# A change to a kernel

A Trainium2 kernel in raw Bass. Each change is traced through the code before it is run; then its result is given, and at the end why.

## The inputs

From the reference program:

~~~python
D_MODEL = 1024
BATCH = 1
SEQ = 256
DEPTH = 2
CHUNK = 64
Q_BLOCK = 128
ROPE_THETA = 500000.0
NORM_EPS = 1e-6
N_MIXERS = 2
DA_HEADS = 8
DA_HEAD_DIM = D_MODEL // (2 * DA_HEADS)
DA_ROT = DA_HEAD_DIM // 4
MLA_HEADS = 16
MLA_Q_RANK = 384
MLA_KV_RANK = 256
MLA_NOPE = 64
MLA_ROPE = 32
MLA_V = 64
FFN_HIDDEN = 2816
CONV_WIDTH = 3
N_DA_LAYERS = (DEPTH + N_MIXERS - 1) // N_MIXERS
N_MLA_LAYERS = DEPTH // N_MIXERS
N_CONV_LAYERS = (DEPTH + N_MIXERS - 1) // N_MIXERS
N_ATTN_LAYERS = DEPTH // N_MIXERS
N_HEADS = 16
N_KV_HEADS = 4
HEAD_DIM = D_MODEL // N_HEADS
GROUP = N_HEADS // N_KV_HEADS
WINDOW = 128
BLOCK = 128
NEG_INF = -1e30
N_BUCKETS = 32
MAX_DISTANCE = 128
PEER_HEADS = 8
N_KEYS = 128
N_EXPERTS = N_KEYS * N_KEYS
PEER_TOPK = 16
QUERY_DIM = 256
SUB_DIM = QUERY_DIM // 2
PEER_CHUNK = 128
RMS_EPS = 1e-6
_drawn_inputs = setup_inputs
def setup_inputs(seed=0):
    out = dict(first_inputs(seed))
    for name, value in second_inputs(seed + 1).items():
        if name != "x":
            out[name + "_2"] = value
    return out
def setup_inputs(seed=0):
    import zlib
    import numpy as np
    out = dict(_drawn_inputs(seed))
    spreads = {}
    factors = {'attn_norm_g': 2.85,
     'ffn_norm_g': 4.421,
     'da_subln_g': 4.836,
     'mla_q_norm_g': 8.0,
     'mla_kv_norm_g': 8.0,
     'ffn_conv_b': 4.578,
     'final_norm_g': 4.127,
     'attn_norm_g_2': 8.0,
     'attn_sink_2': 8.0,
     'rel_bias_2': 8.0,
     'ffn_norm_g_2': 8.0,
     'peer_w_q_2': 3.814,
     'peer_subkeys_2': 3.816,
     'peer_u_2': 4.225,
     'peer_v_2': 3.794,
     'final_norm_g_2': 2.879}
    for name, (base, spread) in spreads.items():
        noise = np.random.default_rng([zlib.crc32(name.encode()), seed]).standard_normal(out[name].shape)
        drawn = base * np.exp(spread * noise) if base else spread * noise
        out[name] = __import__('jax').numpy.asarray(drawn.astype(out[name].dtype))
    for name, factor in factors.items():
        out[name] = (out[name] * factor).astype(out[name].dtype)
    return out
~~~

## The kernel

This version passes the check below. Parts that the changes do not touch are left out, as marked.

~~~python
from contextlib import ExitStack
import numpy as np
import concourse.bass as bass
from concourse import mybir
ALU = mybir.AluOpType
ACT = mybir.ActivationFunctionType
AX = mybir.AxisListType
F32 = mybir.dt.float32
F32R = mybir.dt.float32r
U32 = mybir.dt.uint32
P = 128
T = 256
TT = T // P
D = 1024
KD = D // P
EPS = 1e-6
FFN = 2816
FT = FFN // P
DA_H, DA_DH, DA_ROT = 8, 64, 16
LAMBDA_INIT = 0.8 - 0.6 * float(np.exp(-0.3 * 0))
MLA_H, MLA_QR, MLA_KR, MLA_NOPE, MLA_ROPE, MLA_V = 16, 384, 256, 64, 32, 64
MLA_DQK = MLA_NOPE + MLA_ROPE
MLA_IN = MLA_QR + MLA_KR + MLA_ROPE
GQA_H, GQA_KV, GQA_DH = 16, 4, 64
# ... lines 25 to 28 left out
BLK = 1024
RING = 4
def rope_tables(rot):
    inv = (np.float32(500000.0) ** (-np.arange(0, rot, 2, dtype=np.float32) / np.float32(rot))).astype(np.float32)
    ang = np.arange(T, dtype=np.float32)[:, None] * inv[None]
    return np.cos(ang).astype(np.float32), np.sin(ang).astype(np.float32)
def shape_constants():
# ... lines 36 to 40 left out
    parts = [ident, anti, iota, np.zeros((P, P), np.float32), chunk]
# ... lines 42 to 58 left out
C_IDENT, C_ANTI, C_IOTA, C_MASK = 0, P, 2 * P, 3 * P
C_DCOS = 5 * P
C_DSIN = C_DCOS + TT * DA_ROT // 2
C_MCOS = C_DSIN + TT * DA_ROT // 2
C_MSIN = C_MCOS + TT * MLA_ROPE // 2
C_ALL = C_MSIN + TT * MLA_ROPE // 2
# ... lines 65 to 84 left out
def program(nc, I, consts, hot, out):
# ... lines 86 to 126 left out
        B = plan[f"peer{layer}"][0]
        return B + i if i < LEAD else B + 2 * i - 1
    def v_block(layer, i):
        B = plan[f"peer{layer}"][0] + LEAD
# ... lines 131 to 133 left out
    with ExitStack() as ctx:
# ... lines 135 to 157 left out
        con = sb("con", [P, C_ALL])
# ... lines 159 to 166 left out
        small = sb("small", [P, 256])
# ... lines 168 to 170 left out
        PS = ctx.enter_context(nc.psum_tensor("PS", [P, 8, 512], F32))
        dtab = nc.dram_tensor("rel_bias_table", [GQA_H, 512], F32, kind="Internal").ap()
        def view(start, *dims):
            n = 1
            for d in dims:
                n *= d
            a = arena[:, start:start + n]
            if len(dims) == 1:
                return a
            names = "abcd"[:len(dims)]
            return a.rearrange("p (" + " ".join(names) + ") -> p " + " ".join(names),
                               **{k: d for k, d in zip(names[1:], dims[1:])})
# ... lines 183 to 185 left out
        mask = con[:, C_MASK:C_MASK + 2 * P]
# ... lines 187 to 196 left out
        def S(name):
            if name not in sems:
                sems[name] = ctx.enter_context(nc.semaphore(name))
            return sems[name]
# ... lines 201 to 216 left out
        lam_sum = small[:, 0:2]
        lamt = small[:, 240:248]
        neg_lam = small[:, 4:5]
        ss = small[:, 8:16]
        rstd = small[:, 16:24]
# ... lines 222 to 233 stand in the diff
        minus1 = small[:, 6:7]
        class Att:
            pass
        da = Att()
        da.name, da.nsub, da.nheads, da.e = "da", 2 * DA_H, DA_H, 2 * DA_DH
        da.scale = DA_DH ** -0.5
        da.nqt, da.nkt, da.rows = DA_H, DA_H, P
# ... lines 241 to 247 stand in the diff
        da.place = lambda s: (s // 2, s // 2, s % 2)
        da.sq = view(19968, TT, D)
        da.hb, da.otmp = view(22528, 4, 384), view(24064, TT, P)
        da.tmp = view(21504, 2, TT, 32, DA_ROT // 2)
        mla = Att()
        mla.name, mla.nsub, mla.nheads, mla.e = "mla", MLA_H, MLA_H, MLA_V
        mla.scale = MLA_DQK ** -0.5
# ... lines 255 to 267 stand in the diff
        mla.tmp = view(23872, 2, TT, MLA_H, MLA_ROPE // 2)
        mla.kpe = view(23872 + 1024, TT, MLA_ROPE)
        mla.ktmp = view(23872 + 1100, 2, TT, MLA_ROPE // 2)
        gqa = Att()
        gqa.name, gqa.nsub, gqa.nheads, gqa.e = "gqa", GQA_H, GQA_H, GQA_DH
        gqa.scale = GQA_DH ** -0.5
        gqa.nqt, gqa.nkt, gqa.rows = GQA_H // 2, GQA_KV, P
        gqkv = view(0, TT, (GQA_H + 2 * GQA_KV) * GQA_DH)
# ... lines 276 to 289 stand in the diff
        for a in (da, mla):
            a.segs = [(0, 0, P), (1, P, T)]
            a.blocks = [(0, 0, 0), (1, 0, P), (1, 1, T)]
        gqa.segs = [(0, 0, T), (1, T, T)]
        gqa.blocks = [(0, 0, 0), (0, 1, P), (1, 0, T), (1, 1, T + P)]
# ... lines 295 to 302 stand in the diff
        skT = view(14336, 16, P)
        sv = view(16384, TT, 16, TOPK)
# ... lines 305 to 335 left out
        aux_at, aux_bank = {}, {}
# ... lines 337 to 339 left out
        def _(pe):
            aux_free = []
            acc_free = {}
            bank_free = {}
# ... lines 344 to 363 left out
            def rows_group(B, G0, per, ncol, k0=0, ex=0):
                pair = 2 * (G0 % 2)
                kc, last = k0, k0 + sum(per) - 1
# ... lines 367 to 448 left out
            def turn(name, src):
                base, kcs = xt[name]
                for j in range((kcs + 1) // 2):
                    ks = [k for k in (2 * j, 2 * j + 1) if k < kcs]
# ... lines 453 to 469 left out
            def attention(a, groups):
# ... lines 471 to 491 left out
                def scores(s):
                    qt, kt, c2 = a.place(s)
                    b = aux((nm, "s", s), [(am, 2 * s + 2)], bank())
                    pe.wait_ge(aq, qt + 1)
                    pe.wait_ge(ak, len(a.kT) * (kt + 1))
# ... lines 497 to 506 left out
                def values(s):
                    pe.wait_ge(ap, s + 1)
                    h = s // 2 if a is da else s
                    if a is da and s % 2 == 0 and h >= 2:
# ... lines 511 to 526 stand in the diff
                    for t in range(TT):
                        i = pe.matmul(PS[:, b, t * T:(t + 1) * T], anti,
                                      gqkv[:, t, (GQA_H + GQA_KV) * GQA_DH:(GQA_H + 2 * GQA_KV) * GQA_DH], start=True, stop=True)
                    i.then_inc(aux_full, 1)
                for s in range(a.nsub + 5):
# ... lines 532 to 535 left out
                    if 0 <= s - 3 < a.nsub:
                        turn_weights(s - 3)
                    if s == 5:
                        for g in groups:
# ... lines 540 to 550 stand in the diff
                gelu_made, a_made = S("gelu_made"), S("a_made")
                h0 = (P - LEAD) * layer - LEAD
                def hidden(i, ex=0, exa=0):
# ... lines 554 to 729 left out
            rows_linear("mla_uq", [([2, 1], 512, 0)] * 3)
            rows_linear("mla_ukv", [([2], 512, 3)] * 4)
# ... lines 732 to 738 stand in the diff
            wide("mla_wo", xh, xl, KD)
            ffn(1, "n3")
# ... lines 741 to 748 left out
            for layer in range(2):
                if layer:
                    norm("n6")
                    rows_linear("gqa_qkv", [([2] * 4, 512, 0)] * 3)
# ... lines 753 to 759 stand in the diff
                    wide("gqa_wo", xh, xl, KD)
                norm("n7" if layer else "n5")
# ... lines 762 to 764 left out
        def _(act):
            cp = nc.scalar
            def split(B, size=BLK, ex=0):
                s = B % RING
                act.wait_ge(raw_in[s], landed[B] + 4 * ex)
                if B >= RING:
                    act.wait_ge(split_used, B - RING + 1 + ex)
                cp.activation(hi[:, s, 0:size], raw[:, s, 0:size], ACT.Copy).then_inc(hi_made, 1)
# ... lines 773 to 787 left out
            def norm(name, gain=None):
# ... lines 789 to 791 left out
                def scale(t):
                    act.wait_ge(S("rstd_made"), 2 * i + t + 1)
                    cp.activation(XS[:, t, 512:D], X[:, t, 512:D], ACT.Copy, scale=rstd[:, t:t + 1]).then_inc(xs_made, 1)
                def root(t):
                    act.wait_ge(ms_made, 2 * i + t + 1)
                    cp.activation(ss[:, 6 + t:7 + t], ss[:, 4 + t:5 + t], ACT.Sqrt).then_inc(rt_made, 1)
# ... lines 798 to 816 left out
            def rows_copy(name, g, G0, size, dst, bank_ex=0, ex=0):
                cp.copy(dst(0), PS[:, 2 * (G0 % 2), 0:size]).then_inc(S("copied_act"), 1)
            def attention(a):
                nm = a.name
                w_all = P * len(a.blocks)
                def soft(s):
# ... lines 823 to 829 left out
                    for t, c, w in a.segs:
                        cp.activation(a.S[:, s, c:c + w], a.S[:, s, c:c + w], ACT.Tanh, scale=-1.0,
                                      bias=nmax[:, s, t:t + 1]).then_inc(S(f"{nm}_tanh_made"), 1)
                def probs(s):
                    act.wait_ge(aux_full, aux_at[(nm, "p", s)])
                    if s >= a.ring:
                        act.wait_ge(S(f"{nm}_values_made"), s - a.ring + 1)
                    cp.activation(a.PT[:, s % a.ring, 0:w_all], PS[:, aux_bank[(nm, "p", s)], 0:w_all], ACT.Square,
# ... lines 838 to 844 stand in the diff
                        if j < a.nkt:
                            act.wait_ge(S(f"{nm}_kT_made"), len(a.kT) * (j + 1))
                        cp.activation(a.qT[0:a.rows, j, :], PS[0:a.rows, aux_bank[(nm, "qk", j)], 0:T], ACT.Copy,
# ... lines 848 to 852 left out
                    if a is da and s % 2 == 0 and 0 <= s - 8 < a.nsub:
                        h = (s - 8) // 2
                        act.wait_ge(S("da_o_read"), 2 * h + 2)
                        for t in range(TT):
                            cp.activation(da.sq[:, t, h * a.e:(h + 1) * a.e], da.O[:, t, h * a.e:(h + 1) * a.e], ACT.Square,
                                          accum_out=sst[:, t * DA_H + h:t * DA_H + h + 1]).then_inc(S("da_sq_made"), 1)
                    if a is gqa and s == a.nsub:
                        act.wait_ge(S("sink_diff"), 1)
                        cp.activation(sink_e, sink_e, ACT.Tanh).then_inc(S("sink_tanh"), 1)
                    if a is gqa and s == a.nsub + 1:
                        act.wait_ge(S("sink_recip"), 1)
                        cp.activation(sink_e, sink_e, ACT.Square, scale=2.0, bias=minus1).then_inc(S("sink_exp"), 1)
                splits_to(plan[f"{nm}_wo"][0] + AHEAD)
                if a is da:
                    act.wait_ge(S("da_ms_made"), 1)
                    cp.activation(rst_root, sst, ACT.Sqrt).then_inc(S("da_rt_made"), 1)
# ... lines 869 to 874 left out
            act.dma_start(dtab, dsb[0:GQA_H, :]).then_inc(S("table_out"), 16)
            B, G0 = plan["da_qkv"]
# ... lines 877 to 883 stand in the diff
                    for b in range(4):
                        split(B + 4 * (g + 1) + b, BLK, it * 8)
                    qkv_copy(g, it)
# ... lines 887 to 895 left out
            def ffn(layer, nm, gain):
# ... lines 897 to 900 left out
                def conv_a(g, it=0):
                    act.wait_ge(split_used, B + 4 * g + 4 + it * 8)
                    for n in range(4):
                        col = (2 * g + n if n < 2 else FT + 2 * g + n - 2) + it * 4
                        cp.activation(cbuf[:, g % 2, n, :], PS[:, 2 * ((G0 + g) % 2) + n // 2, (n % 2) * T:(n % 2 + 1) * T],
                                      ACT.Identity, scale=pT[:, bass.ds(W + 4 * FT + col, 1)],
                                      bias=pT[:, bass.ds(W + 6 * FT + col, 1)]).then_inc(S("conv_a"), 1)
# ... lines 908 to 935 left out
            def rows_linear(name, groups, dst):
# ... lines 937 to 943 left out
                def copy(g):
                    act.wait_ge(split_used, ends[g])
                    o = dst(0, g)
                    ps = PS[:, 2 * ((G0 + g) % 2), 0:groups[g][1]]
                    cp.copy(o, ps if len(o.shape) == 2 else ps.rearrange("p (a b) -> p a b", b=o.shape[2])).then_inc(S("copied_act"), 1)
# ... lines 949 to 955 left out
            act.wait_ge(S("copied_dve"), tcopies["mla_in"] + 2)
            act.wait_ge(S("copied_act"), tcopies["mla_in"] + 2)
# ... lines 958 to 963 left out
            cp.activation(sst[:, 4:8], sst[:, 0:4], ACT.Sqrt).then_inc(S("mla_rt"), 1)
# ... lines 965 to 970 left out
            for g in range(4):
                if g < 3:
# ... lines 973 to 979 stand in the diff
            splits_to(plan["mla_wo"][0] + 8 + 2)
            ffn(1, "n3", G_FFN + KD)
# ... lines 982 to 985 left out
            for g in range(6):
                if g < 5:
                    splits_to(B + 4 * g + 8)
                if g < 2:
                    act.wait_ge(split_used, B + 4 * g + 4)
                    p = 2 * ((G0 + g) % 2)
                    cp.copy(cvC[:, 4 * g:4 * g + 4, :].rearrange("p (a c) b -> p a (c b)", a=2), PS[:, p:p + 2, :]).then_inc(S("mix_read"), 1)
# ... lines 993 to 997 left out
                else:
                    act.wait_ge(S("mix_y"), g - 3)
                    k = 4 * (g - 4)
                    cp.copy(actH[:, k:k + 4, :], cvY[:, g - 4, :, :]).then_inc(S("mix_hi"), 1)
            splits_to(plan["cout"][0] + 8 + 2)
            def routing(layer):
# ... lines 1004 to 1021 left out
                def lead(j):
                    act.wait_ge(split_used, u_block(layer, j) + 1)
                    cp.activation(lead_row(layer, j), PS[:, j % 4, 0:T], ACT.Gelu).then_inc(S("lead_gelu"), 1)
# ... lines 1025 to 1027 left out
                cp.activation(tv, tv, ACT.Tanh, scale=0.25).then_inc(S("weights_tanh"), 1)
# ... lines 1029 to 1031 left out
                cp.activation(tv, tv, ACT.Square, scale=2.0, bias=minus1).then_inc(S("weights_exp"), 1)
# ... lines 1033 to 1035 left out
                def batch(b):
                    act.wait_ge(aux_full, n0 + b + 1)
                    src = PS[:, 4 + (n0 + b) % 4, :].rearrange("p (t i) -> p t i", t=4)
                    dst = G[:, :, 4 * b:4 * b + 4].rearrange("p i t -> p t i")
                    cp.copy(dst, src).then_inc(S("dense_read"), 1)
# ... lines 1041 to 1045 left out
            def peer(layer):
# ... lines 1047 to 1050 left out
                def gelu(i, exa=0):
                    act.wait_ge(split_used, u_block(layer, i) + 1 + 2 * exa)
                    act.wait_ge(S("a_made"), a0 + i - 1 + exa)
                    cp.activation(gl[:, i % 2, :], PS[:, 6 + i % 2, 0:T], ACT.Gelu).then_inc(S("gelu_made"), 1)
                def lead_high(i, ex=0):
# ... lines 1056 to 1059 left out
                    cp.activation(Ah[:, i % 2, :], g, ACT.Copy).then_inc(S("lead_high"), 1)
# ... lines 1061 to 1082 left out
            norm("n5", G_FFN2)
            act.dma_start(skT, I["peer_subkeys_2"][0]).then_inc(S("keys_in"), 16)
            routing(0)
# ... lines 1086 to 1096 stand in the diff
            norm("n7", G_FFN2 + KD)
            act.dma_start(skT, I["peer_subkeys_2"][1]).then_inc(S("keys_in"), 16)
            routing(1)
# ... lines 1100 to 1106 left out
        def _(dve):
# ... lines 1108 to 1110 left out
            def link(ins):
                chain[0] += 1
                ins.then_inc(step, 1)
                dve.wait_ge(step, chain[0])
            def last(instructions):
                for ins in instructions:
                    chain[0] += 1
                    ins.then_inc(step, 1)
                dve.wait_ge(step, chain[0])
            def split(B, size=BLK, ex=0):
                s = B % RING
                dve.wait_ge(hi_made, made(B) + ex)
                V.tensor_tensor(lo[:, s, 0:size], raw[:, s, 0:size], hi[:, s, 0:size].bitcast(F32),
                                ALU.subtract).then_inc(lo_made, 1)
# ... lines 1125 to 1151 left out
            def turned(name, gain):
                base, kcs = xt[name]
                for k in range(kcs):
                    b = 4 + (aux_at[(name, k // 2)] - 1) % 4
                    dve.wait_ge(xt_hi, base + min(k - k % 2 + 2, kcs))
                    src = PS[:, b, (k % 2) * T:(k % 2 + 1) * T]
# ... lines 1158 to 1164 left out
            def mean(name, t):
                i, adds, j = norms[name]
                dve.wait_ge(sq_made, 4 * i + 2 * t + 2)
                V.tensor_scalar(ss[:, 4 + t:5 + t], ss[:, 2 * t:2 * t + 1], ss[:, 2 * t + 1:2 * t + 2], EPS, ALU.add,
                                ALU.add).then_inc(ms_made, 1)
# ... lines 1170 to 1191 left out
            def add_x(name, B_end, then, gain):
                _, G0 = plan[name]
                for q, (t, w) in enumerate(quarters):
# ... lines 1195 to 1201 left out
                    V.tensor_tensor(X[:, t, w], X[:, t, w], PS[:, 2 * ((G0 + q % 2) % 2) + t, :], ALU.add).then_inc(x_new, 1)
# ... lines 1203 to 1213 left out
            def rope(x1, x2, cos, sin, t1, t2, o1=None, o2=None):
                last([V.tensor_tensor(t1, x1, sin, ALU.mult), V.tensor_tensor(t2, x2, sin, ALU.mult)])
                o1, o2 = (x1 if o1 is None else o1), (x2 if o2 is None else o2)
# ... lines 1217 to 1234 stand in the diff
                    dve.wait_ge(S(f"{nm}_tanh_made"), 2 * s + 2)
                    dve.wait_ge(S(f"{nm}_comp_made"), s + 1)
                    e = a.S[:, s, 0:cols]
                    V.scalar_tensor_tensor(e, e, -1.0, a.hb[:, s % 4, 0:cols], ALU.add, ALU.mult).then_inc(S(f"{nm}_newton"), 1)
                def finish(s):
                    dve.wait_ge(S(f"{nm}_newton"), s + 1)
                    e = a.S[:, s, 0:cols]
# ... lines 1242 to 1253 stand in the diff
                        if j < a.nkt:
                            dve.wait_ge(aux_full, aux_at[(nm, "qk", j)])
                            n = a.rows // len(a.kT)
                            for c in range(len(a.kT)):
                                V.tensor_copy(a.kT[c][c * n:(c + 1) * n, j, :],
                                              PS[c * n:(c + 1) * n, aux_bank[(nm, "qk", j)], T:2 * T]).then_inc(S(f"{nm}_kT_made"), 1)
# ... lines 1260 to 1263 left out
                    if 0 <= s - 2 < a.nsub:
                        finish(s - 2)
                    if a is da and s % 2 == 1 and s >= 7:
# ... lines 1267 to 1273 stand in the diff
                splits_to(plan[f"{nm}_wo"][0] + AHEAD)
                oview = a.O.rearrange("p t (h e) -> p t h e", e=a.e)
                if a is da:
                    dve.wait_ge(S("da_sq_made"), 2 * DA_H)
                    V.tensor_scalar(sst, sst, 1.0 / (2 * DA_DH), EPS, ALU.mult, ALU.add).then_inc(S("da_ms_made"), 1)
                    dve.wait_ge(S("da_rt_made"), 1)
                    link(rsqrt(sst, rst_root, rst, small[:, 240:256]))
                    for t in range(TT):
                        r = rst[:, t * DA_H:(t + 1) * DA_H].unsqueeze(2).to_broadcast([P, DA_H, a.e])
# ... lines 1283 to 1299 stand in the diff
            dve.wait_ge(aux_full, aux_at["params"])
            b = 4 + (aux_at["params"] - 1) % 4
            link(V.tensor_copy(pT[:, :], PS[:, b, 0:N_COLS]))
# ... lines 1303 to 1315 stand in the diff
            exp_small(lam_sum, lamt[:, 0:2], lamt[:, 2:4].bitcast(mybir.dt.int32), lamt[:, 4:6], lamt[:, 6:8])
            link(V.memset(minus1, -1.0))
            link(V.tensor_scalar(sinks, sinks, 0.25, None, ALU.mult))
            link(V.tensor_scalar(neg_sinks, sinks, -1.0, None, ALU.mult))
            link(V.tensor_scalar(subg, subg, 1.0 - LAMBDA_INIT, None, ALU.mult))
# ... lines 1321 to 1346 stand in the diff
            def ffn(layer):
                B, G0 = plan[f"up{layer}"]
# ... lines 1349 to 1359 left out
                def prod_out(g, it=0):
# ... lines 1361 to 1363 left out
                    V.scalar_tensor_tensor(sil[:, g % 2, :], sil[:, g % 2, :], 1.0, gate, ALU.add, ALU.mult).then_inc(S("gate_made"), 1)
# ... lines 1365 to 1394 left out
            def rows_linear(name, groups, dst):
# ... lines 1396 to 1403 left out
                for g in range(len(groups)):
# ... lines 1405 to 1407 left out
                    V.tensor_copy(dst(1, g), PS[:, 2 * ((G0 + g) % 2) + 1, 0:groups[g][1]]).then_inc(S("copied_dve"), 1)
# ... lines 1409 to 1411 left out
            for x, r in ((0, MLA_QR), (2, MLA_KR)):
                V.tensor_scalar(sst[:, x:x + 2], sst[:, x:x + 2], 1.0 / r, EPS, ALU.mult, ALU.add).then_inc(S("mla_ms"), 1)
# ... lines 1414 to 1421 left out
            dve.wait_ge(S("copied_act"), tcopies["mla_in"] + 2)
            R = MLA_ROPE // 2
            c0 = MLA_QR + MLA_KR
            for t in range(TT):
                cos = con[:, C_MCOS + t * R:C_MCOS + (t + 1) * R]
                sin = con[:, C_MSIN + t * R:C_MSIN + (t + 1) * R]
                rope(proj[:, t, c0:c0 + R], proj[:, t, c0 + R:c0 + 2 * R], cos, sin, mla.ktmp[:, 0, t], mla.ktmp[:, 1, t],
                     mla.kpe[:, t, 0:R], mla.kpe[:, t, R:2 * R])
            for t in range(TT):
                link(V.tensor_copy(mk[:, t, :, MLA_NOPE:MLA_DQK], mla.kpe[:, t, :].unsqueeze(1).to_broadcast([P, MLA_H, MLA_ROPE])))
            rows_linear("mla_uq", [([2, 1], 512, 0)] * 3,
# ... lines 1433 to 1444 stand in the diff
            for t in range(TT):
                cos = con[:, C_MCOS + t * R:C_MCOS + (t + 1) * R].unsqueeze(1).to_broadcast([P, MLA_H, R])
                sin = con[:, C_MSIN + t * R:C_MSIN + (t + 1) * R].unsqueeze(1).to_broadcast([P, MLA_H, R])
                rope(mq[:, t, :, MLA_NOPE:MLA_NOPE + R], mq[:, t, :, MLA_NOPE + R:MLA_DQK], cos, sin,
                     mla.tmp[:, 0, t], mla.tmp[:, 1, t])
            dve.wait_ge(S("copied_act"), tcopies["mla_ukv"] + 4)
            dve.wait_ge(S("copied_dve"), tcopies["mla_ukv"] + 4)
            dve.wait_ge(S("mla_v0"), 4)
            dve.wait_ge(S("mla_v1"), 4)
            V.tensor_copy(small[:, 5:6], neg_lam).then_inc(S("mla_rows_ready"), 1)
# ... lines 1455 to 1461 left out
            for g in range(6):
# ... lines 1463 to 1467 left out
                if g in (2, 3):
# ... lines 1469 to 1475 left out
                    ks = range(4 * (g - 2), 4 * (g - 1))
# ... lines 1477 to 1489 left out
            def routing(layer):
# ... lines 1491 to 1531 left out
                V.tensor_tensor(cand2[:, :, :, 0:TOPK], tv, tv[:, :, :, 0:1].to_broadcast([P, TT, PH, TOPK]), ALU.subtract).then_inc(step, 1)
# ... lines 1533 to 1548 left out
                for c in range(2):
# ... lines 1550 to 1556 left out
                    V.tensor_reduce(sel[:, c].rearrange("p t k -> p (t k)"), seltmp[c].rearrange("p g k m -> p (g k) m"),
                                    AX.X, ALU.add).then_inc(S("sel_made"), 1)
# ... lines 1559 to 1561 left out
                V.reciprocal(tv, tv).then_inc(S("weights_recip"), 1)
# ... lines 1563 to 1566 left out
                V.tensor_tensor(sel[:, 2].rearrange("p t (h k) -> p t h k", h=PH), tv,
                                wsum.unsqueeze(3).to_broadcast([P, TT, PH, TOPK]), ALU.mult).then_inc(S("sel_made"), 1)
# ... lines 1569 to 1578 left out
                def batch(b, ex=0):
# ... lines 1580 to 1584 left out
                    for k in range(4):
                        t = 4 * b + k + 4 * ex
                        V.tensor_scalar(oh[:, b % HOTS, 0, k * P:(k + 1) * P], iota, selT[:, 0, bass.ds(t, 1)],
                                        selT[:, 2, bass.ds(t, 1)], ALU.is_equal, ALU.mult).then_inc(hot, 1)
# ... lines 1589 to 1632 left out
            dve.wait_ge(S("copied_act"), tcopies["gqa_qkv"] + 3)
            dve.wait_ge(S("copied_dve"), tcopies["gqa_qkv"] + 3)
            last([V.tensor_copy(kdup[:, t], gqkv[:, t, D:D + GQA_KV * GQA_DH].rearrange("p (g d) -> p g d", d=GQA_DH)
                                .unsqueeze(2).to_broadcast([P, GQA_KV, 2, GQA_DH])) for t in range(TT)])
            V.tensor_copy(small[:, 5:6], neg_lam).then_inc(S("gqa_rows_ready"), 1)
# ... lines 1638 to 1643 left out
        def _(pool):
            def attention(a):
                cols = a.segs[-1][1] + a.segs[-1][2]
                def double(s):
                    pool.wait_ge(S(f"{a.name}_max_made"), 2 * s + 2)
                    nc.gpsimd.tensor_scalar(twice[:, s, :], nmax[:, s, :], 2.0, None, ALU.mult).then_inc(S(f"{a.name}_twice_made"), 1)
                def plus_one(s):
                    pool.wait_ge(S(f"{a.name}_guess_made"), 2 * s + 2)
                    h = a.hb[:, s % 4, 0:cols]
                    nc.gpsimd.tensor_scalar(h, h, 1.0, None, ALU.add).then_inc(S(f"{a.name}_comp_made"), 1)
# ... lines 1654 to 1660 left out
            for layer in range(2):
# ... lines 1662 to 1665 left out
                for n in range(4):
                    w = slice(2 * n, 2 * n + 2)
                    nc.gpsimd.tensor_tensor(xw[:, w, :], xl[:, w, :].bitcast(F32), xh[:, w, :].bitcast(F32),
                                            ALU.add).then_inc(S("x_whole"), 1)
# ... lines 1670 to 1705 left out
        def _(sp):
# ... lines 1707 to 1753 left out
            def ffn(layer):
# ... lines 1755 to 1757 left out
                def group(it):
                    for b in range(4):
# ... lines 1760 to 1763 left out
                        src = w[:, k:k + 4, bass.ds(FFN * (b % 2) + it * T, T)]
# ... lines 1765 to 1837 left out
    arrays, I = {}, {}
# ... lines 1839 to 1846 left out
        I[name] = nc.dram_tensor("in_" + name, a.shape, mybir.dt.from_np(a.dtype), kind="ExternalInput").ap()
# ... lines 1848 to 1855 left out
~~~

## The check

Each version is built for the chip and then run in the instruction-level simulator with its race detector on. The run must end, and the outputs must be finite and agree with the reference within bounds. A version can fail by a data race, a semaphore race, a deadlock, NaN or inf, wrong values, a read of memory that it has not written, or a refusal by the build. The simulator fills memory that was never written with NaN and refuses most reads of bytes that still belong to an earlier tile.

## Change 1, to the kernel above

~~~diff
--- before.py
+++ after.py
@@ -222,12 +222,11 @@
         sinks = small[:, 24:40]
         neg_sinks = small[:, 40:56]
         subg = small[:, 56:57]
-        ones = small[:, 57:58]
         nmax = small[:, 64:96].rearrange("p (s t) -> p s t", t=TT)
         twice = small[:, 96:128].rearrange("p (s t) -> p s t", t=TT)
-        den = small[:, 96:128].rearrange("p (s t) -> p s t", t=TT)
+        den = small[:, 96:128]
         rden = small[:, 128:160].rearrange("p (s t) -> p s t", t=TT)
-        sink_e = small[:, 160:192].rearrange("p (s t) -> p s t", t=TT)
+        sink_e = small[:, 160:192]
         sst = small[:, 192:208]
         rst = small[:, 208:224]
         rst_root = small[:, 64:80]
@@ -241,7 +240,8 @@
         qkv = view(0, TT, 3 * D)
         da.qsrc = lambda t, j: qkv[:, t, j * P:(j + 1) * P]
         da.ksrc = lambda t, j: qkv[:, t, D + j * P:D + (j + 1) * P]
-        da.v = lambda t, h: qkv[:, t, 2 * D + h * P:2 * D + (h + 1) * P]
+        vda = view(24576, TT, DA_H, 2 * DA_DH + 1)
+        da.v = lambda t, h: vda[:, t, h, :]
         da.qT, da.kT = view(6144, DA_H, T), [view(8192, DA_H, T), view(10240, DA_H, T)]
         da.S, da.PT = view(12288, 16, 384), view(18432, 4, 384)
         da.O = qkv[:, :, 0:D]
@@ -255,13 +255,13 @@
         mla.nqt, mla.nkt, mla.rows = MLA_H, MLA_H, MLA_DQK
         proj = view(0, TT, MLA_IN)
         mq = view(1344, TT, MLA_H, MLA_DQK)
-        mv = view(4416, TT, MLA_H, MLA_V)
+        mv = view(26944, TT, MLA_H, MLA_V + 1)
         mk = view(6464, TT, MLA_H, MLA_DQK)
         mla.qsrc = lambda t, j: mq[:, t, j, :]
         mla.ksrc = lambda t, j: mk[:, t, j, :]
         mla.v = lambda t, h: mv[:, t, h, :]
         mla.qT, mla.kT = view(9536, MLA_H, T), [view(13632, MLA_H, T)]
-        mla.S, mla.PT = view(17728, 16, 384), view(23872, MLA_H, 384)
+        mla.S, mla.PT = view(17728, 16, 384), view(23872, 8, 384)
         mla.O = view(1344, TT, D)
         mla.hb = view(30016, 4, 384)
         mla.place = lambda s: (s, s, 0)
@@ -276,14 +276,14 @@
         kdup = view(3072, TT, GQA_KV, 2, GQA_DH)
         gqa.qsrc = lambda t, j: gqkv[:, t, j * P:(j + 1) * P]
         gqa.ksrc = lambda t, j: kdup[:, t, j, :, :].rearrange("p c d -> p (c d)")
-        vback = view(27648, TT, GQA_KV * GQA_DH)
-        gqa.v = lambda t, h: vback[:, t, (h // 4) * GQA_DH:(h // 4 + 1) * GQA_DH]
+        vback = view(27648, TT, GQA_KV, GQA_DH + 1)
+        gqa.v = lambda t, h: vback[:, t, h // 4, :]
         gqa.hb = view(25600, 4, 512)
-        gqa.qT, gqa.kT = view(4096, 8, T), [view(6144, 4, T), view(28160, 4, T)]
+        gqa.qT, gqa.kT = view(4096, 8, T), [view(6144, 4, T), view(28176, 4, T)]
         gqa.S, gqa.PT = view(7168, 16, 512), view(23552, 4, 512)
         gqa.O = gqkv[:, :, 0:D]
         gqa.place = lambda s: (s // 2, s // 4, s % 2)
-        gbias = view(15360, TT, GQA_H, T)
+        gbias = view(15360, 3, GQA_H, P)
         for a in (da, mla, gqa):
             a.ring = a.PT.shape[1]
             a.need = (lambda s: s) if a is mla else (lambda s: s // 2)
@@ -295,8 +295,12 @@
         def new_pairs(a, s):
             last = a.need(min(s + 2, a.nsub - 1))
             return range(0 if s == 0 else a.need(min(s + 1, a.nsub - 1)) + 1, last + 1)
-        def den_bank(a, h):
-            return 3 + h % 2 if a is da else 4
+        def sums_at(t, s):
+            q = t * 16 + s
+            return q // 7, (q % 7) * 65
+        def sums_in(b):
+            n = min(7, 2 * 16 - 7 * b)
+            return 7 * b, n, PS[:, b, 0:n * 65].rearrange("p (q e) -> p q e", e=65)
         rq = view(0, 16, T)
         rsc = view(4096, TT, 16, P)
         rsc2 = view(8192, TT, 16, P)
@@ -511,16 +515,10 @@
                         pe.wait_ge(S("da_o_read"), 2 * (h - 1))
                     for t in range(TT):
                         ks = [(n, kt) for n, (qt, kt, _) in enumerate(a.blocks) if qt == t]
-                        if a is da:
-                            c = (2 * t + s % 2) * a.e
-                            o = PS[:, h % 3, c:c + a.e]
-                        else:
-                            c = h * a.e
-                            o = PS[:, 2 * t + c // 512, c % 512:c % 512 + a.e]
+                        b, c = (2 * (h % 2) + t, (s % 2) * (a.e + 1)) if a is da else sums_at(t, s)
                         for n, kt in ks:
-                            w = a.PT[:, s % a.ring, n * P:(n + 1) * P]
-                            pe.matmul(o, w, a.v(kt, h), start=(kt == 0), stop=(n == ks[-1][0]))
-                            i = pe.matmul(PS[:, den_bank(a, h), 2 * s + t:2 * s + t + 1], w, ones, start=(kt == 0), stop=(n == ks[-1][0]))
+                            i = pe.matmul(PS[:, b, c:c + a.e + 1], a.PT[:, s % a.ring, n * P:(n + 1) * P], a.v(kt, h),
+                                          start=(kt == 0), stop=(n == ks[-1][0]))
                     i.then_inc(av, 1)
                 if a is gqa:
                     b = aux((nm, "v"), [(S("v_turned"), 1)], bank())
@@ -540,11 +538,14 @@
                             acc_ready(g)
                         if a is gqa:
                             pe.wait_ge(S("v_turned"), 1)
+                        if a is da:
+                            pe.wait_ge(S("copied_act"), 6)
+                            pe.wait_ge(S("copied_dve"), 6)
                     if s >= 5:
                         values(s - 5)
                 ao = S(f"{nm}_o_read")
-                acc_free[groups[-1]] = acc_free[groups[-1] - 1] = [(ao, 2 * DA_H if a is da else 2)]
-                bank_free[4] = [(ao, 2 * DA_H if a is da else 2)]
+                acc_free[groups[-1]] = acc_free[groups[-1] - 1] = [(ao, 2 * DA_H if a is da else 5)]
+                bank_free[4] = [(ao, 2 * DA_H if a is da else 5)]
             def peer(layer):
                 B, G0 = plan[f"peer{layer}"]
                 a0 = layer * P
@@ -732,7 +733,7 @@
             G0 = plan["mla_wo"][1]
             acc_free[G0 - 1] = acc_free[G0 - 3]
             attention(mla, (G0, G0 + 1))
-            acc_free[G0 - 2] = acc_free[G0 - 1] = [(S("mla_o_read"), 2)]
+            acc_free[G0 - 2] = acc_free[G0 - 1] = [(S("mla_o_read"), 5)]
             pe.wait_ge(S("mla_o_made2"), 2)
             turn("omla", lambda t, k: mla.O[:, t, k * P:(k + 1) * P])
             fresh[0] = xt["omla"][0]
@@ -753,7 +754,7 @@
                     G0 = plan["gqa_wo"][1]
                     acc_free[G0 - 1] = acc_free[G0 - 3]
                     attention(gqa, (G0, G0 + 1))
-                    acc_free[G0 - 2] = acc_free[G0 - 1] = [(S("gqa_o_read"), 2)]
+                    acc_free[G0 - 2] = acc_free[G0 - 1] = [(S("gqa_o_read"), 5)]
                     pe.wait_ge(S("gqa_o_made2"), 2)
                     turn("ogqa", lambda t, k: gqa.O[:, t, k * P:(k + 1) * P])
                     fresh[0] = xt["ogqa"][0]
@@ -838,7 +839,8 @@
                                   scale=0.5, bias=minus1).then_inc(S(f"{nm}_pT_made"), 1)
                 if a is gqa:
                     act.wait_ge(aux_full, aux_at[(nm, "v")])
-                    cp.copy(vback.rearrange("p t d -> p (t d)"), PS[:, aux_bank[(nm, "v")], :]).then_inc(S("v_turned"), 1)
+                    cp.copy(vback[:, :, :, 0:GQA_DH],
+                            PS[:, aux_bank[(nm, "v")], :].rearrange("p (t g d) -> p t g d", t=TT, d=GQA_DH)).then_inc(S("v_turned"), 1)
                 for s in range(a.nsub + (8 if a is da else 4)):
                     for j in new_pairs(a, s) if s < a.nsub else ():
                         act.wait_ge(aux_full, aux_at[(nm, "qk", j)])
@@ -877,7 +879,12 @@
             def qkv_copy(g, it=0):
                 ex = it * 2
                 act.wait_ge(split_used, B + 4 * g + 4 + ex * 4)
-                cp.copy(qkv[:, 0, bass.ds(g * 512 + ex * 512, 512)], PS[:, 2 * ((G0 + g) % 2), :]).then_inc(S("copied_act"), 1)
+                src = PS[:, 2 * ((G0 + g) % 2), :]
+                if g >= 4:
+                    cp.copy(vda[:, 0, 4 * g - 16:4 * g - 12, 0:2 * DA_DH],
+                            src.rearrange("p (h e) -> p h e", e=2 * DA_DH)).then_inc(S("copied_act"), 1)
+                else:
+                    cp.copy(qkv[:, 0, bass.ds(g * 512 + ex * 512, 512)], src).then_inc(S("copied_act"), 1)
             splits_to(4)
             with act.Fori(0, 2, 1) as it:
                 for g in (0, 1):
@@ -973,7 +980,7 @@
                     splits_to(B + g + 2)
                 act.wait_ge(split_used, B + g + 1)
                 both = PS[:, 2 * ((G0 + g) % 2), :].rearrange("p (h c d) -> p h c d", h=4, c=2)
-                cp.copy(mv[:, 0, 4 * g:4 * g + 4, :], both[:, :, 1, :]).then_inc(S("mla_v0"), 1)
+                cp.copy(mv[:, 0, 4 * g:4 * g + 4, 0:MLA_V], both[:, :, 1, :]).then_inc(S("mla_v0"), 1)
                 cp.copy(mk[:, 0, 4 * g:4 * g + 4, 0:MLA_NOPE], both[:, :, 0, :]).then_inc(S("copied_act"), 1)
             attention(mla)
             turned("omla", None)
@@ -1086,11 +1093,14 @@
             peer(0)
             norm("n6", G_ATTN2)
             act.wait_ge(S("table_out"), 16)
-            for t in range(TT):
-                for k in range(TT):
-                    src = bass.AP(dtab.tensor, P + P * t - P * k, [[1, P], [512, GQA_H], [1, P]])
-                    act.dma_start(gbias[:, t, :, k * P:(k + 1) * P], src).then_inc(S("bias_in"), 16)
+            def bias_heads(n):
+                for x in range(3):
+                    src = bass.AP(dtab.tensor, 4 * n * 512 + P * (2 - x), [[1, P], [512, 4], [1, P]])
+                    act.dma_start(gbias[:, x, 4 * n:4 * n + 4, :], src).then_inc(S("bias_in"), 16)
+            bias_heads(0)
             rows_linear("gqa_qkv", [([2] * 4, 512, 0)] * 3, lambda t, g: gqkv[:, t, g * 512:(g + 1) * 512])
+            for n in range(1, 4):
+                bias_heads(n)
             attention(gqa)
             turned("ogqa", None)
             splits_to(plan["gqa_wo"][0] + 8 + 2)
@@ -1217,18 +1227,22 @@
                 last([V.tensor_tensor(o1, x1, cos, ALU.mult), V.tensor_tensor(o2, x2, cos, ALU.mult)])
                 last([V.tensor_tensor(o1, o1, t2, ALU.subtract), V.tensor_tensor(o2, o2, t1, ALU.add)])
             def clear_keys(a):
-                last([V.memset(a.kT[0][P // 2:P, :, :], 0.0), V.memset(a.kT[1][0:P // 2, :, :], 0.0)])
+                v = vda if a is da else vback
+                last([V.memset(a.kT[0][P // 2:P, :, :], 0.0), V.memset(a.kT[1][0:P // 2, :, :], 0.0),
+                      V.memset(v[:, :, :, a.e:a.e + 1], 1.0)])
             def attention(a):
                 nm = a.name
                 cols = a.segs[-1][1] + a.segs[-1][2]
-                if a is gqa:
-                    dve.wait_ge(S("bias_in"), 64)
                 def largest(s):
                     dve.wait_ge(aux_full, aux_at[(nm, "s", s)])
                     b = aux_bank[(nm, "s", s)]
+                    if a is gqa and s % 4 == 0:
+                        dve.wait_ge(S("bias_in"), 48 * (s // 4 + 1))
                     for t, c, w in a.segs:
-                        extra = gbias[:, t, s, :] if a is gqa else mask[:, 2 * P - w:2 * P]
-                        V.tensor_tensor_reduce(a.S[:, s, c:c + w], PS[:, b, c:c + w], extra, -1.0,
+                        extra = gbias[:, 1 - t:3 - t, s, :] if a is gqa else mask[:, 2 * P - w:2 * P].unsqueeze(1)
+                        k = w // P if a is gqa else 1
+                        V.tensor_tensor_reduce(a.S[:, s, c:c + w].rearrange("p (k n) -> p k n", k=k),
+                                               PS[:, b, c:c + w].rearrange("p (k n) -> p k n", k=k), extra, -1.0,
                                                neg_sinks[:, s:s + 1] if a is gqa else 3.0e38, ALU.add, ALU.min,
                                                nmax[:, s, t:t + 1]).then_inc(S(f"{nm}_max_made"), 1)
                 def begin(s):
@@ -1242,12 +1256,13 @@
                     V.scalar_tensor_tensor(e, e, 4.0, a.hb[:, s % 4, 0:cols], ALU.add, ALU.mult).then_inc(S(f"{nm}_w_made"), 1)
                 def head_out(h):
                     dve.wait_ge(S("da_values_made"), 2 * h + 2)
-                    o = PS[:, h % 3, :].rearrange("p (t c e) -> p t c e", t=TT, c=2)
-                    link(V.reciprocal(rden[:, 2 * h:2 * h + 2, :], PS[:, den_bank(da, h), 4 * h:4 * h + 4].rearrange("p (s t) -> p s t", t=TT)))
+                    b = 2 * (h % 2)
+                    o = PS[:, b:b + 2, 0:2 * (a.e + 1)].rearrange("p t (c e) -> p t c e", c=2)
+                    link(V.reciprocal(rden[:, 2 * h:2 * h + 2, :].rearrange("p c t -> p t c"), o[:, :, :, a.e]))
                     link(V.tensor_scalar(rden[:, 2 * h + 1, :], rden[:, 2 * h + 1, :], neg_lam, None, ALU.mult))
-                    last([V.tensor_scalar(da.otmp[:, t, :], o[:, t, 0, :], rden[:, 2 * h, t:t + 1], None, ALU.mult) for t in range(TT)])
+                    last([V.tensor_scalar(da.otmp[:, t, :], o[:, t, 0, 0:a.e], rden[:, 2 * h, t:t + 1], None, ALU.mult) for t in range(TT)])
                     for t in range(TT):
-                        V.scalar_tensor_tensor(da.O[:, t, h * a.e:(h + 1) * a.e], o[:, t, 1, :], rden[:, 2 * h + 1, t:t + 1],
+                        V.scalar_tensor_tensor(da.O[:, t, h * a.e:(h + 1) * a.e], o[:, t, 1, 0:a.e], rden[:, 2 * h + 1, t:t + 1],
                                                da.otmp[:, t, :], ALU.mult, ALU.add).then_inc(S("da_o_read"), 1)
                 for s in range(a.nsub + (6 if a is da else 2)):
                     for j in new_pairs(a, s) if s < a.nsub else ():
@@ -1267,7 +1282,8 @@
                         head_out((s - 7) // 2)
                 if a is gqa:
                     dve.wait_ge(S("gqa_max_made"), 2 * GQA_H)
-                    V.tensor_tensor(sink_e, nmax, sinks.unsqueeze(2).to_broadcast([P, GQA_H, TT]), ALU.add).then_inc(S("sink_diff"), 1)
+                    V.tensor_tensor(sink_e.rearrange("p (t s) -> p s t", t=TT), nmax, sinks.unsqueeze(2).to_broadcast([P, GQA_H, TT]),
+                                    ALU.add).then_inc(S("sink_diff"), 1)
                     dve.wait_ge(S("sink_tanh"), 1)
                     link(V.tensor_scalar(sink_e, sink_e, -1.0, 1.0, ALU.mult, ALU.add))
                     V.reciprocal(sink_e, sink_e).then_inc(S("sink_recip"), 1)
@@ -1283,17 +1299,21 @@
                         V.tensor_tensor(oview[:, t], oview[:, t], r, ALU.mult).then_inc(S("da_o_made2"), 1)
                     return
                 dve.wait_ge(S(f"{nm}_values_made"), a.nsub)
-                sums = PS[:, 4, 0:2 * a.nsub].rearrange("p (s t) -> p s t", t=TT)
+                parts = [sums_in(b) for b in range(5)]
+                inv = rden.rearrange("p s t -> p (s t)")
                 if a is gqa:
                     dve.wait_ge(S("sink_exp"), 1)
-                    link(V.tensor_tensor(den, sums, sink_e, ALU.add))
-                    sums = den
-                link(V.reciprocal(rden, sums))
-                for t in range(TT):
-                    pv = PS[:, 2 * t:2 * t + 2, :].rearrange("p a (h e) -> p (a h) e", e=a.e)
-                    r = rden[:, :, t:t + 1].to_broadcast([P, a.nheads, a.e])
-                    V.tensor_tensor(oview[:, t], pv, r, ALU.mult).then_inc(S(f"{nm}_o_read"), 1)
-                dve.wait_ge(S(f"{nm}_o_read"), 2)
+                    last([V.tensor_tensor(den[:, q:q + n], o[:, :, a.e], sink_e[:, q:q + n], ALU.add) for q, n, o in parts])
+                    link(V.reciprocal(inv, den))
+                else:
+                    last([V.reciprocal(inv[:, q:q + n], o[:, :, a.e]) for q, n, o in parts])
+                for q, n, o in parts:
+                    cuts = [q] + [x for x in (16,) if q < x < q + n] + [q + n]
+                    for x0, x1 in zip(cuts, cuts[1:]):
+                        i = V.tensor_tensor(oview[:, x0 // 16, x0 % 16:x0 % 16 + x1 - x0, :], o[:, x0 - q:x1 - q, 0:a.e],
+                                            inv[:, x0:x1].unsqueeze(2).to_broadcast([P, x1 - x0, a.e]), ALU.mult)
+                    i.then_inc(S(f"{nm}_o_read"), 1)
+                dve.wait_ge(S(f"{nm}_o_read"), 5)
                 V.tensor_copy(rstd[:, 4:5], rstd[:, 0:1]).then_inc(S(f"{nm}_o_made2"), 2)
             norm("n0")
             dve.wait_ge(params_in, 16 * N_PARAMS)
@@ -1303,13 +1323,17 @@
             dve.wait_ge(aux_full, aux_at["rel"])
             V.tensor_scalar(dsb[0:GQA_H, :], PS[0:GQA_H, 4 + (aux_at["rel"] - 1) % 4, :], 0.25, None,
                             ALU.mult).then_inc(S("rel_table"), 1)
-            link(V.memset(ones, 1.0))
             V.memset(minus1, -1.0).then_inc(S("params_turned"), 1)
             turned("n0", G_ATTN)
             B, G0 = plan["da_qkv"]
             def qkv_copy(g, it=0):
                 dve.wait_ge(split_used, B + 4 * g + 4 + it * 8)
-                V.tensor_copy(qkv[:, 1, bass.ds(g * 512 + it * 1024, 512)], PS[:, 2 * ((G0 + g) % 2) + 1, :]).then_inc(S("copied_dve"), 1)
+                src = PS[:, 2 * ((G0 + g) % 2) + 1, :]
+                if g >= 4:
+                    V.tensor_copy(vda[:, 1, 4 * g - 16:4 * g - 12, 0:2 * DA_DH],
+                                  src.rearrange("p (h e) -> p h e", e=2 * DA_DH)).then_inc(S("copied_dve"), 1)
+                else:
+                    V.tensor_copy(qkv[:, 1, bass.ds(g * 512 + it * 1024, 512)], src).then_inc(S("copied_dve"), 1)
             splits_to(3)
             link(V.tensor_tensor(lamp, lamv[:, 0:2, :], lamv[:, 2:4, :], ALU.mult))
             link(V.tensor_reduce(lam_sum, lamp, AX.X, ALU.add))
@@ -1321,26 +1345,25 @@
             link(V.tensor_tensor(neg_lam, lam_sum[:, 1:2], lam_sum[:, 0:1], ALU.subtract))
             link(V.tensor_scalar(neg_lam, neg_lam, -LAMBDA_INIT, None, ALU.add))
             splits_to(4)
-            with dve.Fori(0, 2, 1) as it:
-                for g in (0, 1):
-                    for b in range(4):
-                        split(B + 4 * (g + 1) + b, BLK, it * 8)
-                    qkv_copy(g, it)
-            for b in range(4):
-                split(B + 20 + b)
+            heads = qkv[:, :, 0:2 * D].rearrange("p t (x g d) -> p t x g d", x=2, d=DA_DH)
+            R = DA_ROT // 2
+            def rope_heads(x, t):
+                dve.wait_ge(S("copied_act"), 2 * x + 2)
+                dve.wait_ge(S("copied_dve"), 2 * x + 2)
+                cos = con[:, C_DCOS + t * R:C_DCOS + (t + 1) * R].unsqueeze(1).to_broadcast([P, 16, R])
+                sin = con[:, C_DSIN + t * R:C_DSIN + (t + 1) * R].unsqueeze(1).to_broadcast([P, 16, R])
+                rope(heads[:, t, x, :, 0:R], heads[:, t, x, :, R:2 * R], cos, sin, da.tmp[:, 0, t, 0:16], da.tmp[:, 1, t, 0:16])
             clear_keys(da)
-            qkv_copy(4)
+            for g in range(5):
+                for b in range(4):
+                    split(B + 4 * (g + 1) + b)
+                    if g in (2, 4) and b % 2:
+                        rope_heads(g // 2 - 1, b // 2)
+                if g == 4:
+                    V.tensor_copy(small[:, 5:6], neg_lam).then_inc(S("da_rows_ready"), 1)
+                qkv_copy(g)
             qkv_copy(5)
             nxt[0] = B + 24
-            dve.wait_ge(S("copied_act"), 6)
-            dve.wait_ge(S("copied_dve"), 6)
-            heads = qkv[:, :, 0:2 * D].rearrange("p t (g d) -> p t g d", d=DA_DH)
-            R = DA_ROT // 2
-            for t in range(TT):
-                cos = con[:, C_DCOS + t * R:C_DCOS + (t + 1) * R].unsqueeze(1).to_broadcast([P, 32, R])
-                sin = con[:, C_DSIN + t * R:C_DSIN + (t + 1) * R].unsqueeze(1).to_broadcast([P, 32, R])
-                rope(heads[:, t, :, 0:R], heads[:, t, :, R:2 * R], cos, sin, da.tmp[:, 0, t], da.tmp[:, 1, t])
-            V.tensor_copy(small[:, 5:6], neg_lam).then_inc(S("da_rows_ready"), 1)
             attention(da)
             turned("oda", subg)
             wide("da_wo", 8, "n1", G_FFN)
@@ -1433,12 +1456,13 @@
                         lambda t, g: arena[:, 1344 + t * 1536 + g * 512:1344 + t * 1536 + (g + 1) * 512])
             B, G0 = plan["mla_ukv"]
             splits_to(B + 1)
+            link(V.memset(mv[:, :, :, MLA_V:MLA_V + 1], 1.0))
             for g in range(4):
                 if g < 3:
                     splits_to(B + g + 2)
                 dve.wait_ge(split_used, B + g + 1)
                 both = PS[:, 2 * ((G0 + g) % 2) + 1, :].rearrange("p (h c d) -> p h c d", h=4, c=2)
-                V.tensor_copy(mv[:, 1, 4 * g:4 * g + 4, :], both[:, :, 1, :]).then_inc(S("mla_v1"), 1)
+                V.tensor_copy(mv[:, 1, 4 * g:4 * g + 4, 0:MLA_V], both[:, :, 1, :]).then_inc(S("mla_v1"), 1)
                 V.tensor_copy(mk[:, 1, 4 * g:4 * g + 4, 0:MLA_NOPE], both[:, :, 0, :]).then_inc(S("copied_dve"), 1)
             dve.wait_ge(S("copied_act"), tcopies["mla_uq"] + 3)
             dve.wait_ge(S("copied_dve"), tcopies["mla_uq"] + 3)
~~~

### Trace

1. The hunks, in order.
- Names in `small`: `ones` goes; `den` and `sink_e` become flat 32-column views.
- da: V moves to `vda` at 24576, `[2, 8, 129]`.
- mla: `mv` moves to 26944, `[2, 16, 65]`; `PT` shrinks to 8 slots at 23872.
- gqa: `vback` becomes `[2, 4, 65]`, the second `kT` starts at 28176, `gbias` becomes `[3, 16, 128]`.
- `sums_at` and `sums_in` replace `den_bank`.
- PE values: one matmul with an extra column of ones; new waits on `copied_act` and `copied_dve` at s = 5; `o_read` targets 2 become 5.
- ACT: `vback` copy, `qkv_copy`, `mv` copy, `bias_heads` on semaphore `bias_in`.
- DVE: `clear_keys`, `largest`, `head_out`, sink layout, final division, unrolled qkv loop with `rope_heads`, memset of the `mv` ones.

2. Arena ranges. `vda` is 2064 words, 24576 to 26640, above `da.otmp`, which ends at 24320. `mla.PT` is 8*384 = 3072, ending at 26944, where `mv` starts; `mv` ends at 29024, below `mla.hb` at 30016. `mla.tmp`, `kpe` and `ktmp` sit below 26944. `vback` is 520 words, 27648 to 28168, below 28176; that `kT` ends at 29200. `gbias` ends at 15360 + 6144 = 21504, below `gqa.PT` at 23552. No printed overlap among simultaneous users.

3. PSUM sums for mla and gqa. `q = t*16 + s`; s = 0 gives bank 0 column 0 and bank 2 column 130; s = 7 gives bank 1 column 0 and bank 3 column 130; s = 15 gives bank 2 column 65 and bank 4 column 195. The largest column end is 6*65 + 65 = 455, inside 512. Could one group's `start` damage another? The Trainium skill's PSUM page says `first_mm` clears bits over the bank, not data. Each group finishes before the next starts in PE program order, so no open group loses its bits.

4. da banks. Head h uses banks 2*(h%2) and the next, columns 0 and 129, ending at 258. Is two pairs enough where three banks rotated before? Head 2 waits `da_o_read` at 2*(2-1) = 2, which is both reads of head 0; head 7 waits 12, heads 0 to 5. That closes reuse. `head_out` sees `o` as [P, t, c, 129]; `o[:, :, :, a.e]` is [P, t, c], matched by `rden` rearranged to t, c.

5. The ones columns. `clear_keys(da)` writes `vda[..., 128:129]` through `last`, before the DVE signals `da_rows_ready`. V data comes from copies 4 and 5; PE now waits for six `copied_act` and six `copied_dve` before `values(0)`. The `mv` memset is a `link` before `mla_rows_ready`. The `vback` ones are cleared by the same function, its gqa call being left out; the data are covered by `v_turned`. `ones` has no remaining printed reader.

6. The unrolled DVE loop. g = 0 splits B+4..B+7 and g = 4 splits B+20..B+23, the old sequence. At g = 2, b = 1, `rope_heads(0, 0)` waits for 2 copies on each engine. DVE made its own; ACT issues copy 1 before its split of B+12, whose `hi_made` the DVE has already consumed. At g = 4 the count is 4, with ACT copy 3 issued before its split of B+20. No cycle. q is columns 0 to 1023, groups 0 and 1; k is groups 2 and 3, so the counts match the data.

7. mla ring of 8. `probs(8)` waits `values_made` at 1, the read of slot 0; `probs(15)` waits at 8. PE runs `values(s - 5)`, and da already runs a ring of 4 in the same schedule, with a tighter distance. No hang is visible.

8. Final division. Parts are 7, 7, 7, 7, 4 sums, so `o_read` gains 5, matching `wait_ge(..., 5)` and the PE targets. Part 2 covers q = 14..20 and is cut at 16, giving t = 0 heads 14, 15 and t = 1 heads 0..4. Only the second piece increments. Can the first still be writing `O` when PE reads? VectorE is a strict FIFO queue; that settles issue, while completion of the first piece before the increment of the second is less firmly stated. This stays a small doubt. `sink_e` is written through "p (t s) -> p s t", so flat index t*16 + s agrees with `den`.

9. Bias contents. Old source offset was P + P*t - P*k. New block x has P*(2 - x). t = 0 takes x = 1, 2: offsets 128, 0. t = 1 takes x = 0, 1: offsets 256, 128. Both match. The largest column read is 256 + 127 + 127 = 510, inside 512. Operand shapes in `largest` are [P, 2, 128] for gqa and [P, 1, w] for the others, consistent in all three tensors.

10. Bias semaphore. Each `bias_heads(n)` issues three DMAs, each `.then_inc(S("bias_in"), 16)`. Group 0 is issued before `rows_linear("gqa_qkv", ...)`; groups 1, 2, 3 follow it back to back. That is 12 DMAs and a final value of 192. The old code had 4 DMAs and one wait at 64, the full total, which only all of them can meet.
The new waits are `dve.wait_ge(S("bias_in"), 48 * (s // 4 + 1))`: 48 at s = 0, 96 at s = 4, 144 at s = 8, 192 at s = 12. Does 48 mean that group 0 landed? It would if group 0 had finished before group 1 was issued. ACT waits on nothing of `bias_in` between them in the printed lines: the only visible step is `rows_linear`, whose waits concern `split_used` and `raw_in`.

11. Do DMAs on one queue finish in order? The Trainium skill's DMA page says completion is not FIFO per issuing engine, and that with DMAs in flight sharing one semaphore, later ones' early engine increments can fill the count of an earlier one. At s = 4 the case is plain: groups 1, 2 and 3 are all in flight, and 96 can be made of 48 from group 0, 32 from group 1 and 16 from group 2, while one group 1 block has not landed. DVE then reads `gbias[:, 1 - t:3 - t, 4, :]` as it is being written. Only the wait at 192 is unambiguous. The time `rows_linear` takes makes group 0 likely to land early, but is not an order, and it does nothing for groups 1 to 3.

12. Could another wait cover it? The only other printed use of `gbias` is `largest` itself; no engine waits for 192 before s = 12. The stream code keeps one semaphore per ring slot, `raw_in[s]`, while `bias_in` is shared by all groups. The suspicion stands.

13. Ranking. The partial waits on `bias_in` can be met by different increments on every schedule where groups 1 to 3 overlap, and the race detector is on. The unread piece in step 8 is a weaker doubt and is met later in the gqa pass, though earlier for mla; FIFO execution makes it likely to hold. Layout, banks, ones columns and counts close. The forecast is a semaphore race on `bias_in`, with the underlying read of `gbias` unordered.

Verdict before the run: it fails with a semaphore race (chance of passing: 17 in 100).

### Result

The version failed with a semaphore race.

~~~text
SemaphoreRace: DVE (I-13179) waits for semaphore $200 bias_in >= 48, which can be met by Activation (I-9805) (incremented it to 16), Activation (I-9806) (incremented it to 32), Activation (I-9807) (incremented it to 48) and also by Activation (I-9850) (incremented it to 160), Activation (I-9851) (incremented it to 176), Activation (I-9852) (incremented it to 192): on hardware the wait may pass after either.
~~~

## Trying a fix

Steps 10 and 11 found this fault. The wait `bias_in >= 48` is the one at s = 0; I-9805 to I-9807 are group 0's blocks, and I-9850 to I-9852, ending at 192, are group 3's. Each head group needs a semaphore of its own.

~~~diff
--- before.py
+++ after.py
@@ -1097,5 +1097,5 @@
                 for x in range(3):
                     src = bass.AP(dtab.tensor, 4 * n * 512 + P * (2 - x), [[1, P], [512, 4], [1, P]])
-                    act.dma_start(gbias[:, x, 4 * n:4 * n + 4, :], src).then_inc(S("bias_in"), 16)
+                    act.dma_start(gbias[:, x, 4 * n:4 * n + 4, :], src).then_inc(S(f"bias_in{n}"), 16)
             bias_heads(0)
             rows_linear("gqa_qkv", [([2] * 4, 512, 0)] * 3, lambda t, g: gqkv[:, t, g * 512:(g + 1) * 512])
@@ -1238,5 +1238,5 @@
                     b = aux_bank[(nm, "s", s)]
                     if a is gqa and s % 4 == 0:
-                        dve.wait_ge(S("bias_in"), 48 * (s // 4 + 1))
+                        dve.wait_ge(S(f"bias_in{s // 4}"), 48)
                     for t, c, w in a.segs:
                         extra = gbias[:, 1 - t:3 - t, s, :] if a is gqa else mask[:, 2 * P - w:2 * P].unsqueeze(1)
~~~

Three DMAs add 16 each to their group's semaphore, so 48 is its full total and no other increment can meet the wait. Heads 4n to 4n + 3 are read only after group n's wait. The patch needs three more semaphores; `$200` suggests room below 256, but the total is not visible. The larger risk is a hidden second fault in the gqa pass, such as the `vback` ones or the uncounted first piece of step 8. A pass is likelier. Chance of passing: 79 in 100.

The patched version passed the check.

The run confirms that the two edited lines pass the check together; the patched version was not run on a chip. The patch cures the fault: each 48 is now its semaphore's full total. It gives up no overlap and no part of the change, and costs three more semaphores, which the build accepted. The risks that the forecast names, the `vback` ones and step 8's uncounted piece, raised no error. No other printed line needs the same repair.

## Why change 1 failed

The Trainium skill's DMA page decides the case: completion is not FIFO per issuing engine, and DMAs in flight that share a semaphore can fill each other's count. Before the change the DVE waited once for 64, the full total of four DMAs, and that protected `gbias`. A chip could be harmed: `largest` could read blocks still being written. How often was not measured.

The trace in hindsight. The forecast was right. Steps 10 and 11 decided it, and both hold; step 11's example adds up, 48 + 32 + 16 = 96.

Step 9 holds: the offsets match the old ones, and its largest column, 510, is correct. Step 8's doubt about the first piece of part 2 is settled by the patched version, which keeps that code and passes, for the checker only. Steps 5 and 10 rested partly on left-out lines: the gqa call of `clear_keys` and the body of `rows_linear`.

To carry over. When one wait for a semaphore's full DMA total is split into partial thresholds, check that each batch has its own semaphore, or that every increment a threshold does not count is ordered after the wait for that threshold or after the increments which it counts; an issuer that waits for one batch before it issues the next gives the second order.
